# A change to a kernel

A Trainium2 kernel in raw Bass. Each change is traced through the code before it is run; then its result is given, and at the end why.

## The inputs

From the reference program:

~~~python
D_MODEL = 1024
BATCH = 1
SEQ = 256
DEPTH = 2
CHUNK = 64
N_META = 16
N_PAD = CHUNK - N_META
N_MIXERS = 2
RMS_EPS = 1e-6
L2_EPS = 1e-6
GDN_QK_HEADS = 8
GDN_V_HEADS = 16
GDN_HEAD_DIM = 128
GDN_CONV = 4
GDN_KEY_DIM = GDN_QK_HEADS * GDN_HEAD_DIM
GDN_VAL_DIM = GDN_V_HEADS * GDN_HEAD_DIM
GDN_QKV_DIM = 2 * GDN_KEY_DIM + GDN_VAL_DIM
GDN_IN = GDN_QKV_DIM + GDN_VAL_DIM + 2 * GDN_V_HEADS
ML_HEADS = 4
ML_QK_DIM = 128
ML_V_DIM = 256
ML_GATE_CAP = 15.0
ML_QK_TOT = ML_HEADS * ML_QK_DIM
ML_V_TOT = ML_HEADS * ML_V_DIM
ML_IN = 2 * ML_QK_TOT + 2 * ML_V_TOT + 2 * ML_HEADS
FFN_DIM = 2816
FFN_CONV = 3
N_GDN_LAYERS = (DEPTH + 1) // 2
N_ML_LAYERS = DEPTH // 2
DEPTH_2 = 1
MEM_LEN = 256
CHUNK_2 = 128
SG_GROUPS = 8
SG_GROUP_DIM = 64
SG_WIDTH = SG_GROUPS * SG_GROUP_DIM
MLA_HEADS = 8
MLA_NOPE = 64
MLA_ROPE = 32
MLA_V = 64
MLA_QK = MLA_NOPE + MLA_ROPE
MLA_Q_RANK = 384
MLA_KV_RANK = 256
MLA_WIDTH = MLA_HEADS * MLA_V
MEM_HEADS = 4
MEM_HEAD_DIM = 128
N_BRANCH = 3
def setup_inputs(seed=0):
    out = dict(first_inputs(seed))
    for name, value in second_inputs(seed + 1).items():
        if name != "x":
            out[name + "_2"] = value
    return out
def setup_inputs(seed=0):
    import zlib
    import numpy as np
    out = dict(_drawn_inputs(seed))
    spreads = {}
    factors = {'ffn_conv_b': 4.093,
     'ffn1_norm_2': 5.904,
     'mix_norm_2': 5.487,
     'b_gate_2': 8.0,
     'sg_ln_g_2': 22.352,
     'sg_ln_b_2': 47.763,
     'sg_b_2': 3.609,
     'mla_cq_norm_2': 8.0,
     'mla_ckv_norm_2': 8.0,
     'mla_q_norm_2': 8.0,
     'mla_k_norm_2': 8.0,
     'mem_norm_2': 8.0,
     'mem_q_norm_2': 8.0,
     'mem_k_norm_2': 8.0,
     'ffn2_norm_2': 6.057}
    for name, (base, spread) in spreads.items():
        noise = np.random.default_rng([zlib.crc32(name.encode()), seed]).standard_normal(out[name].shape)
        drawn = base * np.exp(spread * noise) if base else spread * noise
        out[name] = __import__('jax').numpy.asarray(drawn.astype(out[name].dtype))
    for name, factor in factors.items():
        out[name] = (out[name] * factor).astype(out[name].dtype)
    return out
~~~

## The kernel

This version passes the check below. Parts that the changes do not touch are left out, as marked.

~~~python
from contextlib import ExitStack
import numpy as np
import concourse.bass as bass
from concourse import mybir
F32 = mybir.dt.float32
F32R = mybir.dt.float32r
I32 = mybir.dt.int32
ALU = mybir.AluOpType
ACT = mybir.ActivationFunctionType
AX_X = mybir.AxisListType.X
P = 128
D = 1024
DB = D // P
SEQ = 256
META = 16
T = META + SEQ
TILES = [(0, META), (META, P), (META + P, P)]
HQ, HV = 8, 16
FF = 2816
FB = FF // P
ML_H = 4
MLA_H, NOPE, ROPE, QK = 8, 64, 32, 96
MEM_H = 4
EPS = 1e-6
NEG = -1e30
TWO_PI_HI = 6.28125
TWO_PI_LO = float(np.float32(2 * np.pi - 6.28125))
ROUND = 12582912.0
PI_IN = 3.1415925
SLOTS = 4
SLOT = 2048
SPLIT_SLOTS = 2
WORK = 23552
BANKS = 4
A_STEP = 384
A_AT = 17408
A2_AT = 18944
LIVE = META - 2
MIXED = (T, T - LIVE)
FED = (T, SEQ)
PHASES = [
    ("gdn_ba", 1, 1, 1, 8, False), ("gdn_qkv", 16, 2, 1, 16, True), ("gdn_z", 8, 2, 1, 16, True), ("gdn_out", 8, 1, 1, 16, True),
    ("up0", 22, 2, 1, 16, True), ("down0", 16, 1, 2, 11, True),
    ("ml_gates", 1, 1, 1, 8, False), ("ml_in", 12, 2, 1, 16, True), ("ml_out", 4, 2, 1, 16, True),
    ("up1", 22, 2, 1, 16, True), ("down1", 16, 1, 2, 11, True),
    ("up2", 22, 2, 1, 16, True), ("down2", 16, 1, 2, 11, True),
    ("in_uv", 4, 2, 1, 16, True), ("in_cq_kr", 2, 2, 1, 16, True), ("in_ckv", 1, 2, 1, 16, True), ("mem_k", 2, 2, 1, 16, False),
    ("in_qm", 2, 2, 1, 16, True),
    ("mla_q", 2, 4, 1, 12, False), ("mla_k", 1, 8, 1, 16, False), ("mla_v", 1, 2, 1, 8, False), ("mem_v", 2, 2, 1, 16, False),
    ("in_gates", 12, 2, 1, 16, True),
    ("branches", 8, 3, 1, 12, True), ("mix_out", 4, 2, 1, 16, True),
    ("up3", 22, 2, 1, 16, True), ("down3", 16, 1, 2, 11, True),
]
STORED = ["gdn_ba", "gdn_qkv", "gdn_z", "gdn_out", "up0", "down0", "ml_gates", "ml_in", "ml_out", "up1", "down1", "up2", "down2",
          "in_uv", "in_cq_kr", "in_qm", "in_ckv", "in_gates", "mla_q", "mla_k", "mla_v", "mem_k", "mem_v", "branches", "mix_out",
          "up3", "down3"]
CROSSED = ("down0", "down1", "down2")
WIDE = ("up2", "down2", "in_uv", "in_cq_kr", "in_ckv", "in_qm", "mix_out", "up3", "down3")
def part_of(ph, j):
    return (0, 2, 1, 3)[j] if ph.name in CROSSED and j < 4 else j
class Phase:
    def __init__(self, name, slabs, parts, per_product, blocks, split):
        self.name, self.slabs, self.parts, self.per_product, self.blocks, self.split = name, slabs, parts, per_product, blocks, split
        self.products = slabs * parts // per_product
        self.turn = SLOTS * per_product if parts < BANKS and per_product > 1 else SLOTS
def plan():
    out, slab, product, part = {}, 0, 0, 0
    for args in PHASES:
        ph = Phase(*args)
        ph.slab0, ph.product0, ph.part0 = slab, product, part
        slab += ph.slabs
        product += ph.products
        part += ph.slabs * ph.parts
        ph.end = product
        out[ph.name] = ph
    word = 0
    for name in STORED:
        ph = out[name]
        ph.word0 = word
        word += ph.slabs * ph.blocks * P * P
    return out, slab, word
PLAN, SLABS, STREAM_WORDS = plan()
RESIDUAL, HALVES_OF = ("down2", "mix_out", "down3"), {}
for _name in WIDE:
    HALVES_OF[_name] = sum(PLAN[_n].products for _n in HALVES_OF if (_n in RESIDUAL) == (_name in RESIDUAL))
SLAB_OF = [ph for ph in PLAN.values() for _ in range(ph.slabs)]
SPLITS = [n for n in range(SLABS) if SLAB_OF[n].split]
SPLIT_AT = {n: i for i, n in enumerate(SPLITS)}
def done_value(n):
    ph = SLAB_OF[n]
    return ph.part0 + (n - ph.slab0 + 1) * ph.parts
CONST_COLS, PARAM_COLS = {}, {}
def columns(table, sizes):
    at = 0
    for name, n in sizes:
        table[name] = (at, n)
        at += n
    return at
N_CONST = columns(CONST_COLS, [
    ("ident", P), ("ones", P), ("causal", T), ("level", 7 * P), ("rot", QK), ("inv_freq", 1),
    ("row_of", 31), ("score_mask", 3 * P), ("tri", P),
    ("l2_scale", 1), ("l2_eps", 1), ("eps", 1)])
N_PARAM = columns(PARAM_COLS, [
    ("norm_w", 8 * DB), ("gdn_conv", 32 * 4), ("ffn_conv", 2 * 2 * FB * 3), ("ffn_bias", 2 * 2 * FB),
    ("gdn_norm", 1), ("a_log", 1), ("dt_bias", 1), ("ml_gate_i", 1), ("ml_gate_f", 1), ("ml_norm", 8),
    ("ffn1_norm", DB), ("mix_norm", DB), ("ffn2_norm", DB), ("mem_norm", DB), ("b_gate", 24),
    ("sg_g", 4), ("sg_b", 4), ("cq_norm", 3), ("ckv_norm", 2), ("q_norm", 1), ("k_norm", 1),
    ("mq_norm", 1), ("mk_norm", 1)])
class Steps:
    def __init__(self, make_sem, counts):
        self.make_sem, self.counts, self.sems = make_sem, counts, {}
        self.pos, self.seen = {}, {}
    def sem(self, name):
        if name not in self.sems:
            self.sems[name] = self.make_sem(name)
        return self.sems[name]
    def begin(self, name):
        self.pos[name] = 0
    def inc(self, ins, name, step=None):
        self.pos[name] = self.pos.get(name, 0) + 1
        if step is not None:
            key = (name, step)
            assert self.seen.get(key, self.pos[name]) == self.pos[name], key
            self.seen[key] = self.pos[name]
        self.seen[name] = max(self.seen.get(name, 0), self.pos[name])
        return ins.then_inc(self.sem(name), 1)
    def value(self, name, step, turn=0):
        per = self.counts.get(name, 1)
        at = per if step == "last" else self.counts.get((name, step), 1)
        if self.counts and step != "last" and (name, step) not in self.counts:
            raise KeyError((name, step))
        return at if isinstance(turn, int) and turn == 0 else turn * per + at
    def at(self, name, step="last", turn=0):
        return self.sem(name), self.value(name, step, turn)
    def own(self, eng, name, turn=0):
        n = self.pos.get(name, 0)
        if n > 0:
            eng.wait_ge(self.sem(name), n if isinstance(turn, int) and turn == 0 else turn * self.counts.get(name, 1) + n)
def program(nc, x_t, meta_t, mem_t, positions, stream, consts, params, sg_w_t, sg_bias, out_t, counts):
    with ExitStack() as ctx:
        sem_list = []
        def make_sem(name):
            s = ctx.enter_context(nc.semaphore(name))
            sem_list.append(s)
            return s
        S = Steps(make_sem, counts)
        def sb(name, shape, dt=F32):
            return ctx.enter_context(nc.sbuf_tensor(name, shape, dt))
        ring = sb("ring", [P, SLOTS, SLOT])
        with nc.sbuf_tensor("w_spare", [P, 2 * SPLIT_SLOTS * SLOT], F32) as t:
            spare = t
        w_hi = sb("w_hi", [P, SPLIT_SLOTS, SLOT], F32R)
        w_lo = sb("w_lo", [P, SPLIT_SLOTS, SLOT], F32R)
        Cn = sb("consts_sb", [P, N_CONST])
        Pm = sb("params_sb", [P, N_PARAM])
        hs = sb("hs", [P, DB, T])
        a = sb("a", [P, DB, T])
        mix = sb("mix", [P, DB, T])
        sq = sb("sq", [P, DB, T])
        rs = sb("rs", [P, 2, T])
        with nc.sbuf_tensor("work_r", [P, WORK], F32R) as t:
            work_r = t
        work = sb("work", [P, WORK])
        ps = [ctx.enter_context(nc.psum_tensor(f"bank{i}", [P, 512], F32))[:, :] for i in range(8)]
        def cn(name, lo=0, n=None):
            at, size = CONST_COLS[name]
            return Cn[:, at + lo:at + lo + (size if n is None else n)]
        def pm(name, col=0):
# ... lines 169 to 184 left out
        class Unit:
# ... lines 186 to 191 left out
            def ready(self, eng, m=0):
                later = 1 if self.ph.name in CROSSED and self.at + m == 0 else 0
                eng.wait_ge(product_done, self.more + (self.ph.part0 + (self.at + m + 1) * self.ph.per_product + later))
            def bank(self, m=0):
                return ps[(self.ph.product0 + self.at + m) % BANKS]
            def free(self, ins, m=0):
                return ins.then_inc(bank_free[(self.ph.product0 + self.at + m) % BANKS], 1)
# ... lines 199 to 203 left out
        def split_slab(eng, which, s, ph=None, i=None):
# ... lines 205 to 208 left out
            if which == "hi":
# ... lines 210 to 212 left out
                eng.activation(w_hi[:, slot, 0:size], raw_w, ACT.Copy).then_inc(hi_done, 1)
# ... lines 214 to 216 left out
        def prepare(eng, which, name):
            first = SPLIT_AT[PLAN[name].slab0]
# ... lines 219 to 221 left out
        def each_product(eng, name, size, body, table=None, turns=None, split=None, late=None, lag=0, between=None,
                         split_last=False, begin=None, end=None, tail=None):
            ph = PLAN[name]
            per_turn = SLOTS * ph.parts // ph.per_product // size
            total = ph.products // size
            head = lag * size // ph.parts
# ... lines 228 to 247 left out
            def unit(j, i, per_turn_, end=None):
                if between is not None and j * size * ph.per_product % ph.parts == 0:
                    between(j * size * ph.per_product // ph.parts)
                body_first = split_last or begin == "body" and j == 0
                if body_first:
                    body(Unit(ph, size, j, i, per_turn_))
                if split_last and late is not None and j >= lag:
                    late(Unit(ph, size, j - lag, i, per_turn_))
# ... lines 256 to 262 left out
                if not body_first:
                    body(Unit(ph, size, j, i, per_turn_))
                if end == "body":
                    ahead(slabs[-1], None)
                if not split_last and late is not None and j >= lag:
                    late(Unit(ph, size, j - lag, i, per_turn_))
            for j in range(lag):
                unit(j, 0, 0)
            done = lag
            if turns >= 2:
                if table is not None:
                    eng.preload_act_table(table)
                with eng.Fori(0, turns) as i:
                    for j in range(lag, lag + per_turn):
# ... lines 277 to 284 left out
            for j in range(total - lag if late is not None else total, total):
                late(Unit(ph, size, j, 0, 0))
        def third_slab(eng, which, name):
            s = SPLIT_AT[PLAN[name].slab0] + SPLIT_SLOTS
# ... lines 289 to 293 left out
        def stream_pe(pe, name, x, n, between=None, lead=0, after_block=None, after_lead=None):
            ph = PLAN[name]
            kb = ph.blocks // ph.parts
            def slab(j, i, looped):
# ... lines 298 to 305 left out
                for m in range(ph.parts):
                    part = part_of(ph, j) if ph.parts == 1 else j * ph.parts + m
                    b = ph.product0 + part // ph.per_product
                    free = b // BANKS + 1
                    begins, ends = part % ph.per_product == 0, part % ph.per_product == ph.per_product - 1
                    if begins:
                        pe.wait_ge(bank_free[b % BANKS], i * (ph.turn * ph.parts // ph.per_product // BANKS) + free if looped else free)
# ... lines 313 to 368 left out
        def split_act(act, use, src, hi, blocks, n, ready=None):
            S.begin("x_hi")
            per = blocks // STEPS
            for i in range(STEPS):
                if ready is not None:
                    ready(per * i + per - 1)
                k = slice(per * i, per * i + per)
                S.inc(act.activation(hi[:, k, 0:n], src[:, k, 0:n], ACT.Copy), "x_hi", i)
# ... lines 377 to 383 left out
        def split_input(pe, hi, lo, n, arrive=None):
# ... lines 385 to 411 left out
        def norm_act(act, use, src, blocks, n, width, ready=None, kind="norm", table=True):
            if src is not None:
                for k in range(blocks):
                    if ready is not None:
                        ready(k)
# ... lines 417 to 460 left out
        def norm_dve(dve, use, n, src, gain, dst, blocks, add=None, kind="norm", after=None):
# ... lines 462 to 467 left out
            for k in range(blocks + (1 if after is None else 2)):
                if k < blocks:
                    S.inc(dve.scalar_tensor_tensor(out=dst(k), in0=src(k), scalar=gain(k), in1=rms_of[kind][:, 0, 0:n],
                                                   op0=ALU.mult, op1=ALU.mult), f"{kind}_dve", f"k{k}")
                if add is not None and 1 <= k <= blocks:
                    dve.wait_ge(*S.at(f"{kind}_dve", f"k{k - 1}", use))
                    S.inc(dve.tensor_tensor(add[1](k - 1), add[1](k - 1), dst(k - 1), ALU.add), "norm_add", k - 1)
# ... lines 475 to 477 left out
        def rown_squares(act, squares):
            for src, dst in squares:
                act.activation(dst, src, ACT.Square).then_inc(S.sem("rown_squares"), 1)
# ... lines 481 to 542 left out
        hid_hi, hid_lo = (area(i * FB * T, FB, T, of=work_r) for i in range(2))
        hid1_hi, hid1_lo = (area(i * FB * SEQ, FB, SEQ, of=work_r) for i in range(2))
        f_at = 2 * FB * T
# ... lines 546 to 572 left out
        BA = Unit(PLAN["gdn_ba"], 1, 0, 0, 0)
        def rows_raw_dve(dve):
            BA.ready(dve)
            S.inc(dve.tensor_tensor(row[R_BETA], BA.bank()[0:HV, 0:T], rs[0:HV, 0, :], ALU.mult), "rows_dve", "raw")
            BA.free(dve.tensor_tensor(row[R_Z], BA.bank()[32:32 + HV, 0:T], rs[32:32 + HV, 0, :], ALU.mult))
# ... lines 578 to 625 left out
        at, n = PARAM_COLS["gdn_conv"]
        gdn_taps = Pm[:, at:at + n].rearrange("p (b t) -> p b t", t=4)
        def qkv_act(act):
            def project(un):
                act.wait_ge(*S.at("qkv_dve", turn=un.u))
                act.wait_ge(*S.at("qkv_act", turn=un.u))
                un.ready(act)
                act.activation(raw_c[:, un.j % 4, 3:T + 3], un.bank()[:, 0:T], ACT.Copy)
                un.free(act.activation(conv_y[:, un.j % 4, :], un.bank()[:, 0:T], ACT.Copy, scale=gdn_taps[:, un.u, 3:4]))
            def silu(un):
                S.begin("qkv_act")
                act.wait_ge(*S.at("qkv_dve", turn=un.u + CONV_AHEAD))
                S.inc(act.activation(qkv[:, un.u, :], conv_y[:, un.j % 4, :], ACT.Silu), "qkv_act", "silu")
# ... lines 639 to 652 left out
            each_product(act, "gdn_qkv", 1, project, split="hi", late=silu, lag=2, between=beside)
        def qkv_dve(dve):
            def body(un):
# ... lines 656 to 678 left out
            each_product(dve, "gdn_qkv", 1, body, split="lo", between=beside)
# ... lines 680 to 692 left out
        def bank(c, i):
            return ps[4 * (c % 2) + i]
# ... lines 695 to 772 left out
                inc(dve.tensor_copy(St0[:, 4 * b:4 * b + 4, :], tile4(ps[b])), "S" if b else None)
# ... lines 774 to 776 left out
        def first_act(act):
            inc = lambda ins, step=None: S.inc(ins, "first_act", step)
            act.wait_ge(*S.at("first_pe", "X"))
            inc(act.activation(c0["X"], ps[7][0:META, 256:512].rearrange("p (a b) -> p a b", b=META), ACT.Copy), "X")
            for l in range(1, L0):
                act.wait_ge(*S.at("first_pe", f"Y{l}"))
                inc(act.activation(c0["Y"], ps[7][0:META, 0:256].rearrange("p (a b) -> p a b", b=META), ACT.Copy), f"Y{l}")
            act.wait_ge(*S.at("first_pe", "vn"))
            for b in range(4):
                inc(act.activation(vb0[0:META, 4 * b:4 * b + 4, :], tile4(ps[2 + b][0:META, :]), ACT.Copy), "vn" if b == 3 else None)
            ahead_exp(act, 0)
            act.wait_ge(*S.at("first_pe", "S"))
            for b in (2, 3):
                inc(act.activation(St0[:, 4 * b:4 * b + 4, :], tile4(ps[b]), ACT.Copy), "S" if b == 3 else None)
            act.wait_ge(*S.at("first_pe", "o"))
            inc(act.activation(qkv[:, 16:32, 0:META], ps[6][:, 0:256].rearrange("p (a b) -> p a b", b=META), ACT.Copy), "o")
# ... lines 793 to 868 left out
        def ahead_v(act, t):
            S.begin("ahead_act")
            v = work[:, 16 * T:32 * T].rearrange("p (g h t) -> p g h t", h=4, t=T)[:, t, :, META:T]
            S.inc(act.activation(vs[:, :, META:T], v, ACT.Copy), "ahead_act", "v")
# ... lines 873 to 952 left out
            inc(dve.tensor_tensor(St2, St2, tile4(bank(1, 3)), ALU.add), "S")
        def group_act(act, g, last):
# ... lines 955 to 957 left out
            for c in CHUNKS:
                B = buf[c]
                act.wait_ge(*S.at("scan_pe", f"tok{c}", g))
                for h in range(4):
                    ins = act.activation(B["vb"][:, h, :], bank(c, 1)[:, h * P:(h + 1) * P], ACT.Copy, scale=cv[:, c, 0, g, h:h + 1])
                inc(ins, f"vb{c}")
                act.wait_ge(*S.at("scan_pe", f"X{c}", g))
                inc(act.activation(B["X"], tile4(bank(c, 2)), ACT.Copy), f"X{c}")
                act.wait_ge(*S.at("scan_pe", f"Y{c}.1", g))
                inc(act.activation(buf[c]["Y"], tile4(bank(c, 0)), ACT.Copy), f"Y{c}.1")
            for l in range(1, L1):
                for c in CHUNKS if l > 1 else ():
                    act.wait_ge(*S.at("scan_pe", f"Y{c}.{l}", g))
                    inc(act.activation(buf[c]["Y"], tile4(bank(c, 0)), ACT.Copy), f"Y{c}.{l}")
                for c in CHUNKS if l < TOP else ():
                    act.wait_ge(*S.at("scan_pe", f"X{c}.{l}", g))
                    inc(act.activation(buf[c]["X"], tile4(bank(c, 1)), ACT.Copy), f"X{c}.{l}")
                if l == 3 and not last:
                    ahead_v(act, g + 1)
            for c in CHUNKS:
                act.wait_ge(*S.at("scan_pe", f"wT{c}", g))
                inc(act.activation(buf[c]["Am"], tile4(bank(c, 0)), ACT.Copy), f"wT{c}")
            for c in CHUNKS:
                t0, n = TILES[c]
                act.wait_ge(*S.at("scan_pe", f"vn{c}", g))
                inc(act.activation(buf[c]["X"], tile4(bank(c, 1)), ACT.Copy), f"vn{c}")
# ... lines 984 to 986 left out
                dst = work[:, 16 * T:32 * T].rearrange("p (g h t) -> p g h t", h=4, t=T)[:, g, :, t0:t0 + n]
                ins = act.activation(dst, tile4(bank(c, 2)), ACT.Copy)
# ... lines 989 to 1114 left out
        def gate_act(act):
            def body(un):
                un.ready(act)
                act.wait_ge(*S.at("gate_dve", turn=un.u))
                un.free(act.activation(zs[:, un.j % 4, :], un.bank()[:, 0:T], ACT.Silu))
            def high(un):
# ... lines 1121 to 1123 left out
                ins = act.activation(O_HI[:, un.u, :], qkv[:, 16 + un.u, :], ACT.Copy)
                if un.u % 2:
                    S.inc(ins, "x_hi", un.u // 2)
            each_product(act, "gdn_z", 1, body, split="hi", late=high, lag=4, turns=0)
        def gate_dve(dve):
            def body(un):
# ... lines 1130 to 1144 left out
            each_product(dve, "gdn_z", 1, nothing, split="lo", late=body, lag=2, turns=0)
            low(6)
            low(7)
        def evac_mix_act(act, name, n):
            def body(un):
                un.ready(act)
                square(act, un.j, un.bank()[:, 0:n], n)
                un.free(act.activation(mix[:, un.j, 0:n], un.bank()[:, 0:n], ACT.Copy))
            act.preload_act_table(ACT.Sqrt)
            each_product(act, name, 1, body, turns=0, split="hi", end="hold")
        def mix_was_read(eng, name):
            for j in range(4, 8):
                Unit(PLAN[name], 1, j, 0, 0).was_read(eng)
# ... lines 1158 to 1162 left out
        def conv_up_act(act, layer):
            taps, bias = ffn_params(layer)
            w = FED[layer]
            def project(un):
                p2 = un.j % 2
                act.wait_ge(*S.at("up_pool", turn=un.u + FB * layer))
# ... lines 1169 to 1173 left out
            def silu(un):
                S.begin("up_act")
                act.wait_ge(*S.at("up_dve", turn=un.u + FB * layer + 2))
                act.wait_ge(*S.at("up_pool", turn=un.u + FB * layer))
                S.inc(act.activation(silu_g[un.j % 2][:, 0:w], y_gu[un.j % 2][:, 0, 0:w], ACT.Silu), "up_act")
            each_product(act, f"up{layer}", 2, project, ACT.Silu, split="hi", late=silu, lag=1,
                         tail=lambda: third_slab(act, "hi", f"down{layer}"))
        def conv_up_dve(dve, layer):
            taps, bias = ffn_params(layer)
            n, w, at = MIXED[layer], FED[layer], (2, 0)[layer]
            def body(un):
                p2 = un.j % 2
                dve.wait_ge(*S.at("up_tap", turn=un.u + FB * layer))
                dve.wait_ge(*S.at("up_dve", turn=un.u + FB * layer))
                for m in range(2):
                    un.ready(dve, m)
                    un.free(dve.tensor_tensor(raw[p2][:, m, at:at + n], un.bank(m)[:, 0:n], rs[:, 0, 0:n], ALU.mult), m)
            def late(un):
                p2 = un.j % 2
                S.begin("up_dve")
                for t in range(2):
                    if t:
                        S.own(dve, "up_dve", un.u + FB * layer + 2)
                    for m in range(2):
                        if t == 0:
                            dve.wait_ge(*S.at("up_tap", m, turn=un.u + FB * layer + 2))
                        y = y_gu[p2][:, m, 0:w]
                        S.inc(dve.scalar_tensor_tensor(out=y, in0=raw[p2][:, m, t:t + w], scalar=taps[:, un.u, m, t:t + 1], in1=y,
                                                       op0=ALU.mult, op1=ALU.add), "up_dve")
            each_product(dve, f"up{layer}", 2, body, split="lo", late=late, lag=1, split_last=True)
        def conv_up_pool(pool, layer):
            w, hi, lo = FED[layer], (hid_hi, hid1_hi)[layer], (hid_lo, hid1_lo)[layer]
            def body(un):
# ... lines 1207 to 1215 left out
            each_product(pool, f"up{layer}", 2, body)
        MG = Unit(PLAN["ml_gates"], 1, 0, 0, 0)
# ... lines 1218 to 1232 left out
        def ml_rows_dve(dve):
            inc = lambda ins, step=None: S.inc(ins, "mlr_dve", step)
            own = lambda: S.own(dve, "mlr_dve")
            MG.ready(dve)
            inc(dve.tensor_tensor(mrow[M_LI], MG.bank()[0:ML_H, 0:T], rs[0:ML_H, 0, 0:T], ALU.mult))
            MG.free(dve.tensor_tensor(mrow[M_T], MG.bank()[32:32 + ML_H, 0:T], rs[32:32 + ML_H, 0, 0:T], ALU.mult))
# ... lines 1239 to 1287 left out
        def ml_in_act(act):
            def body(un):
# ... lines 1290 to 1304 left out
            each_product(act, "ml_in", 1, body, turns=0, split="hi", between=between, end="hold")
        def ml_in_dve(dve):
            def body(un):
                un.ready(dve)
                un.free(dve.tensor_tensor(mlT[:, un.u, :], un.bank()[:, 0:T], rs[:, 0, 0:T], ALU.mult))
# ... lines 1310 to 1314 left out
            each_product(dve, "ml_in", 1, body, turns=0, split="lo", between=between, begin="body", end="hold")
# ... lines 1316 to 1332 left out
        def ml_values_act(act, c):
            t0, n = TILES[c]
            for q in range(2):
                act.wait_ge(*S.at("ml_pe", f"v{c}.{q}"))
                S.inc(act.activation(v_tok[0:n, c, 4 * q:4 * q + 4, :], tile4(ps[4 + 2 * (c % 2) + q][0:n, :]), ACT.Copy), "ml_act", f"v{c}.{q}")
        def ml_read(eng, last):
            for j in range(last - 4, last):
                Unit(PLAN["ml_in"], 1, j, 0, 0).was_read(eng)
# ... lines 1341 to 1383 left out
        def ml_act(act):
# ... lines 1385 to 1387 left out
            def squares(h):
# ... lines 1389 to 1393 left out
                for m in range(2):
                    inc(act.activation(hT[:, 2 * h + m, :], ml_bank(h, 1 + m)[:, 0:T], ACT.Copy), f"raw{h}" if m else None)
# ... lines 1396 to 1400 left out
            def high(h):
                for k in (2 * h, 2 * h + 1):
                    act.wait_ge(*S.at("mln_dve", k))
                    S.inc(act.activation(ML_HI[:, k, 0:MIXED[1]], hT[:, k, LIVE:T], ACT.Copy), "x_hi", k)
# ... lines 1405 to 1422 left out
                    w = Wt[h][c][0:n, :]
                    inc(dve.scalar_tensor_tensor(out=w, in0=ml_scores(h, c)[0:n, :], scalar=P ** -0.5, in1=w, op0=ALU.mult, op1=ALU.mult),
                        f"P{h}.{c}")
            def denominator(h):
                dve.wait_ge(*S.at("ml_pe", f"num{h}"))
                if h >= 2:
                    dve.wait_ge(*S.at("ml_act", f"den_sq{h - 2}"))
                d, dn = den[h % 2][:, 0, :], ml_bank(h, 3)[:, 0:T]
                inc(dve.scalar_tensor_tensor(out=d, in0=dn, scalar=-1.0, in1=bc2[:, 1, h, :], op0=ALU.mult, op1=ALU.max))
                own()
                inc(dve.tensor_tensor(d, d, dn, ALU.max), f"den{h}")
            def scale(h):
                dve.wait_ge(*S.at("ml_act", f"root{h}"))
                inc(dve.reciprocal(mrms[:, h, :], mrms[:, h, :]))
                own()
                dve.wait_ge(*S.at("mlg_pool", h))
                for k in (2 * h, 2 * h + 1):
                    S.inc(dve.scalar_tensor_tensor(out=hT[:, k, LIVE:T], in0=mlT[:, 16 + k, LIVE:T], scalar=pm("ml_norm", k), in1=mrms[:, h, LIVE:T],
                                                   op0=ALU.mult, op1=ALU.mult), "mln_dve", k)
            def low(h):
                for k in (2 * h, 2 * h + 1):
                    dve.wait_ge(*S.at("x_hi", k, 5))
                    S.inc(dve.tensor_tensor(ML_LO[:, k, 0:MIXED[1]], hT[:, k, LIVE:T], ML_HI[:, k, 0:MIXED[1]].bitcast(F32), ALU.subtract), "x_lo", k)
            weights(0)
            weights(1)
            prepare(dve, "lo", "ml_out")
            denominator(0)
            denominator(1)
            scale(0)
            weights(2)
            scale(1)
            weights(3)
            S.begin("x_lo")
            low(0)
            low(1)
            denominator(2)
            denominator(3)
            scale(2)
            low(2)
            scale(3)
            low(3)
        h2 = hs[:, :, META:T]
        memn = area(4096, DB, SEQ)
        mem_sq0 = area(0, DB, SEQ)
        kmem = mix[:, :, :].rearrange("p a b -> p (a b)")[:, 0:1024].rearrange("p (a b) -> p a b", b=SEQ)
        vmem = mix[:, :, :].rearrange("p a b -> p (a b)")[:, 1024:2048].rearrange("p (a b) -> p a b", b=512)
        keep_at = 6144
        hid2 = area(keep_at, FB, 2 * SEQ, of=work_r)
        hid2_hi, hid2_lo = hid2[:, :, 0:SEQ], hid2[:, :, SEQ:2 * SEQ]
        sg2 = [area(keep_at + 2 * FB * SEQ + i * SEQ, SEQ) for i in range(4)]
        h2_new = mix[:, 0:4, 0:SEQ]
        def mem_pool(pool):
            pool.wait_ge(*S.at("norm_add", 7, 3))
            pool.dma_start(memn, mem_t.rearrange("(k p) t -> p k t", p=P)).then_inc(S.sem("mem_in"), 16)
            pool.wait_ge(S.sem("mem_in"), 16)
            for k in range(DB):
                S.inc(pool.tensor_tensor(mem_sq0[:, k, :], memn[:, k, :], memn[:, k, :], ALU.mult), "mem_squares")
            for k in range(1, DB):
                S.own(pool, "mem_squares")
                S.inc(pool.tensor_tensor(mem_sq0[:, 0, :], mem_sq0[:, 0, :], mem_sq0[:, k, :], ALU.add), "mem_squares")
        def mem_norm_pe(pe):
            pe.wait_ge(*S.at("mem_squares"))
            S.inc(pe.matmul(stat["mem"][:, 0:SEQ], ones, mem_sq0[:, 0, :], start=True, stop=True), "mem_pe", "sums")
        def mem_k_act(act, products):
            for j in products:
                un = Unit(PLAN["mem_k"], 1, j, 0, 0)
                un.ready(act)
                un.free(act.activation(kmem[:, j, :], un.bank()[:, 0:SEQ], ACT.Copy))
        def mem_v_act(act):
            for j in range(4):
                un = Unit(PLAN["mem_v"], 1, j, 0, 0)
                un.ready(act)
                un.free(act.activation(vmem[:, j % 2, j // 2 * SEQ:(j // 2 + 1) * SEQ], un.bank()[:, 0:SEQ], ACT.Copy))
        def mem_v_pe(pe, j):
            ph = PLAN["mem_v"]
            n, b = ph.slab0 + j // 2, ph.product0 + j
            pe.wait_ge(weights_in[n % SLOTS], 16 * (n // SLOTS + 1))
            pe.wait_ge(bank_free[b % BANKS], b // BANKS + 1)
            for k in range(8):
                mm = pe.matmul(ps[b % BANKS][:, 0:SEQ], memn[:, k, j % 2 * P:(j % 2 + 1) * P], ring[:, n % SLOTS, k * SEQ:(k + 1) * SEQ],
# ... lines 1503 to 1524 stand in the diff
                dve.wait_ge(*S.at("up_silu", turn=turn(un)))
                S.inc(dve.tensor_tensor(h2_new[:, un.j % 4, :], h2_new[:, un.j % 4, :], sg2[un.j % 4], ALU.mult), "up_hid")
            each_product(dve, name, 2, body, split="lo", late=late, lag=1, split_last=True)
        def up_pool2(pool, name):
            def body(un):
                turn = un.u + (FB if name == "up3" else 0) + 4
                h = h2_new[:, un.j % 4, :]
                pool.wait_ge(*S.at("up_hid", turn=un.u + (FB if name == "up3" else 0)))
                S.begin("hid_pool")
                S.inc(pool.tensor_copy(hid2_hi[:, un.u, :], h), "hid_pool")
                S.own(pool, "hid_pool", turn)
                S.inc(pool.tensor_tensor(hid2_lo[:, un.u, :], h, hid2_hi[:, un.u, :].bitcast(F32), ALU.subtract), "hid_pool")
            each_product(pool, name, 2, body)
        input_of = {SEQ: (h2, A2_HI, A2_LO), MIXED[1]: (hs[:, :, LIVE:T], A_HI, A_LO), T: (hs, A_HI, A_LO)}
        def input_act(act, k, gain_of, n=SEQ, whole=None):
            src, hi, lo = input_of[n]
            if k == 0:
                S.begin("x_hi")
            S.inc(act.activation(hi[:, k, 0:n], src[:, k, 0:n], ACT.Copy, scale=gain_of(k)), "x_hi", k)
            if whole is not None:
                S.inc(act.activation(whole[:, k, 0:n], src[:, k, 0:n], ACT.Copy, scale=gain_of(k)), "whole_input", k)
            square(act, k, src[:, k, 0:n], n, "pre")
        def input_dve(dve, k, use, gain_of, n=SEQ):
            src, hi, lo = input_of[n]
            if k == 0:
                S.begin("x_lo")
            dve.wait_ge(*S.at("x_hi", k, use))
            S.inc(dve.scalar_tensor_tensor(out=lo[:, k, 0:n], in0=src[:, k, 0:n], scalar=gain_of(k), in1=hi[:, k, 0:n].bitcast(F32),
                                           op0=ALU.mult, op1=ALU.subtract), "x_lo", k)
        def input_scale_dve(dve, use, n=SEQ):
            S.begin("pre_dve")
            dve.wait_ge(*S.at("pre_act", "rms", use))
            S.inc(dve.reciprocal(rs[:, 0, 0:n], rs[:, 1, 0:n]), "pre_dve", "rstd")
            S.own(dve, "pre_dve", use)
        def hidden_arrives(pe, sem, turn0):
            def arrive(k):
                if k == 0:
                    pe.wait_ge(*S.at(sem, turn=turn0 + FB - 4))
                elif k > FB - 4:
                    pe.wait_ge(*S.at(sem, turn=turn0 + k))
            return arrive
        def hidden_input(pe, hi, lo, n, sem, turn0):
            return split_input(pe, hi, lo, n, hidden_arrives(pe, sem, turn0))
        def add_halves(dve, un, m, dst):
            S.begin("halves")
            turn = HALVES_OF[un.ph.name] + un.at + un.more + m if isinstance(un.more, int) else un.more + (HALVES_OF[un.ph.name] + un.at + m)
            S.inc(dve.tensor_copy(dst, un.bank(m)[:, SEQ:2 * SEQ]), "halves")
            S.own(dve, "halves", turn)
            S.inc(dve.tensor_tensor(dst, dst, un.bank(m)[:, 0:SEQ], ALU.add), "halves")
            S.own(dve, "halves", turn)
        def summed_dve(dve, un, m, dst):
            add_halves(dve, un, m, dst)
            un.free(dve.tensor_tensor(dst, dst, scale2, ALU.mult), m)
        def residual_dve(dve, un, scale):
            dst = h2[:, un.u, :]
            S.begin("added")
            turn = HALVES_OF[un.ph.name] + un.at + un.more if isinstance(un.more, int) else un.more + (HALVES_OF[un.ph.name] + un.at)
            S.inc(dve.scalar_tensor_tensor(out=dst, in0=un.bank()[:, SEQ:2 * SEQ], scalar=scale, in1=dst, op0=ALU.mult, op1=ALU.add), "added")
            S.own(dve, "added", turn)
            un.free(dve.scalar_tensor_tensor(out=dst, in0=un.bank()[:, 0:SEQ], scalar=scale, in1=dst, op0=ALU.mult, op1=ALU.add))
        def down_dve(dve, name, late=None):
            each_product(dve, name, 1, lambda un: (
                un.ready(dve), residual_dve(dve, un, 0.5)),
                split="lo", late=late, lag=1 if late else 0, turns=0 if late else None, end="hold" if late else None)
        def residual_input_act(act, name, gain_of):
            each_product(act, name, 1, lambda un: (un.was_read(act), input_act(act, un.j, gain_of)), turns=0, split="hi", end="hold")
        def phase_read(eng, name, upto=None):
            ph = PLAN[name]
            total = ph.products if upto is None else upto
            for j in range(max(0, total - 4), total):
                Unit(ph, 1, j, 0, 0).was_read(eng)
        u_at = 6144
        cqT = area(u_at + 2048, 4, SEQ)
        qmT = area(u_at + 3072, MEM_H, SEQ)
        ckvT = area(u_at + 4096, 2, SEQ)
        gate_at = u_at + 4608
        gat = area(gate_at, 3, DB, SEQ)
        br_at = gate_at + 6144
        yT = [area(br_at, 4, SEQ), area(4096, 4, SEQ), area(5120, 4, SEQ)]
        uT = yT[0]
# ... lines 1605 to 1619 left out
        def project_dve(dve, name, dst):
            each_product(dve, name, 1, lambda un: (
                un.ready(dve), summed_dve(dve, un, 0, dst(un.j))), turns=0, split="lo")
        def uv_act(act):
            def body(un):
# ... lines 1625 to 1627 left out
            each_product(act, "in_uv", 1, body, turns=0, split="hi", begin="split")
# ... lines 1629 to 1671 left out
        def sg_tok_act(act):
            for c in range(2):
                act.wait_ge(*S.at("sg_pe", f"tok{c}"))
                S.inc(act.activation(sg_tok[:, c, :], ps[6 + c], ACT.Copy), "sg_act", f"tok{c}")
# ... lines 1676 to 1744 left out
        MQ, MK, MV = PLAN["mla_q"], PLAN["mla_k"], PLAN["mla_v"]
# ... lines 1746 to 1765 left out
        def mla_q_act(act):
            for h in range(8):
                un = Unit(MQ, 1, h, 0, 0)
                un.ready(act)
                S.inc(act.activation(sq_q[0:QK, h, :], un.bank()[0:QK, 0:SEQ], ACT.Square), "mla_act")
                un.free(act.activation(qk16[0:QK, h, :], un.bank()[0:QK, 0:SEQ], ACT.Identity, scale=pm("q_norm")[0:QK, :]))
# ... lines 1772 to 1777 left out
        def mla_v_act(act):
            act.wait_ge(*S.at("sg_dve", "y3"))
            for c in range(2):
                un = Unit(MV, 1, c, 0, 0)
                un.ready(act)
                un.free(act.activation(vtk[:, c, :], un.bank(), ACT.Copy))
        def mla_k_dve(dve):
            dve.wait_ge(*S.at("rown_act", "root", 2))
            for h in range(8):
                un = Unit(MK, 1, h, 0, 0)
                un.ready(dve)
                un.free(dve.tensor_tensor(qk16[0:QK, 8 + h, :], un.bank()[0:QK, 0:SEQ], cqT[0:QK, 3, :], ALU.add))
# ... lines 1790 to 1818 left out
        def mem_rows_dve(dve):
            for h in range(4):
                Unit(PLAN["in_qm"], 1, h, 0, 0).was_read(dve)
# ... lines 1822 to 1906 left out
        def turn_act(act, h):
            act.wait_ge(*S.at("att_pe", f"t{h}"))
            if head(h)[0]:
                S.inc(act.activation(probT[h % 2][:, 0:SEQ], ps[6][:, 0:SEQ], ACT.Copy), "att_act")
                S.inc(act.activation(probT[h % 2][:, SEQ + P:2 * SEQ], ps[6][:, SEQ + P:2 * SEQ], ACT.Copy), "att_act", f"pt{h}")
            else:
                S.inc(act.activation(probT[h % 2], ps[6], ACT.Copy), "att_act", f"pt{h}")
        def values_act(act, h):
            act.wait_ge(*S.at("att_pe", f"pv{h}"))
            o, dst = head(h)[-1]
            S.inc(act.activation(dst, o, ACT.Copy), "att_act", f"o{h}")
# ... lines 1918 to 1931 left out
        def gates_act(act):
# ... lines 1933 to 1947 left out
            each_product(act, "in_gates", 1, nothing, split="hi", between=between)
# ... lines 1949 to 1956 left out
        def gates_dve(dve):
# ... lines 1958 to 1961 left out
            each_product(dve, "in_gates", 1, lambda un: (
                un.ready(dve), un.free(dve.tensor_tensor(gat[:, un.j // DB, un.j % DB, :], un.bank()[:, 0:SEQ], scale2, ALU.mult))),
# ... lines 1964 to 1970 left out
        def split_branch_act(act, m):
            S.inc(act.activation(Y_HI[:, 4 * m:4 * m + 4, :], yT[m], ACT.Copy), "y_hi", m)
# ... lines 1973 to 1976 left out
        def branches_dve(dve):
            def body(un):
# ... lines 1979 to 1981 left out
                for m in range(3):
                    un.ready(dve, m)
                    dve.wait_ge(*S.at("gate_act", f"gate{c}"))
                    un.free(dve.tensor_tensor(merged[:, c, :] if m == 0 else gated[c % 2][m - 1], un.bank(m)[:, 0:SEQ], gat[:, m, c, :],
                                              ALU.mult), m)
            each_product(dve, "branches", 3, body, turns=0, split="lo", split_last=True)
        def branches_pool(pool):
            for c in range(8):
                un = Unit(PLAN["branches"], 3, c, 0, 0)
# ... lines 1991 to 1996 left out
        def mix_out_dve(dve):
            each_product(dve, "mix_out", 1, lambda un: (
                un.ready(dve), residual_dve(dve, un, 1.0)),
                split="lo", late=lambda un: input_dve(dve, un.j, 10, gain("ffn2_norm")), lag=1, turns=0, end="hold")
# ... lines 2001 to 2008 left out
        def _(sp):
# ... lines 2010 to 2026 left out
            phase_read(sp, "down3")
# ... lines 2028 to 2030 left out
        def _(pool):
# ... lines 2032 to 2043 left out
            up_pool2(pool, "up2")
            square_sums_pool(pool, 4, "pre", 4, SEQ)
            phase_read(pool, "down2")
# ... lines 2047 to 2051 left out
            up_pool2(pool, "up3")
        @block.scalar
        def _(act):
# ... lines 2055 to 2062 left out
            for k in range(DB):
                S.inc(act.activation(mix[:, k, :], hs[:, k, :], ACT.Copy, scale=pm("norm_w", k)), "ba_input", k)
# ... lines 2065 to 2068 left out
            for k in range(DB):
# ... lines 2070 to 2072 left out
                S.inc(act.activation(A_HI[:, k, 0:T], a[:, k, :], ACT.Copy), "x_hi", k)
# ... lines 2074 to 2084 left out
            for layer in range(2):
# ... lines 2086 to 2097 left out
                prepare(act, "hi", f"up{layer}")
# ... lines 2099 to 2104 left out
            prepare(act, "hi", "up2")
# ... lines 2106 to 2109 left out
            up_act(act, "up2")
            norm_act(act, 0, None, 8, SEQ, D, kind="mem")
            residual_input_act(act, "down2", gain("mix_norm"))
# ... lines 2113 to 2118 left out
            each_product(act, "in_cq_kr", 1, nothing, turns=0, split="hi")
# ... lines 2120 to 2123 left out
            each_product(act, "in_ckv", 1, nothing, turns=0, split="hi")
# ... lines 2125 to 2132 left out
            each_product(act, "in_qm", 1, nothing, turns=0, split="hi")
# ... lines 2134 to 2146 left out
            each_product(act, "branches", 3, nothing, split="hi")
            split_act(act, 9, merged, M_HI, 8, SEQ, ready=lambda k: act.wait_ge(*S.at("merge_pool", k)))
            residual_input_act(act, "mix_out", gain("ffn2_norm"))
            prepare(act, "hi", "up3")
            norm_act(act, 5, None, 8, SEQ, D, kind="pre")
            up_act(act, "up3")
            each_product(act, "down3", 1, nothing, split="hi")
        @block.vector
        def _(dve):
# ... lines 2156 to 2163 left out
            dve.memset(rs[:, 0, 36:40], 0.0).then_inc(S.sem("hid_pool"), 4 * 2)
# ... lines 2165 to 2172 left out
            dve.wait_ge(S.sem("hid_pool"), 8)
# ... lines 2174 to 2200 left out
            each_product(dve, "gdn_out", 1, nothing, turns=0, split="lo", end="hold")
            for layer in range(2):
                if layer:
# ... lines 2204 to 2207 left out
                    each_product(dve, "ml_out", 1, nothing, turns=0, split="lo", end="hold")
# ... lines 2209 to 2216 left out
                prepare(dve, "lo", f"up{layer}")
# ... lines 2218 to 2221 left out
                each_product(dve, f"down{layer}", 1, nothing, turns=0, split="lo", end="hold")
# ... lines 2223 to 2226 left out
                prepare(dve, "lo", "up2" if layer else "ml_in")
            input_scale_dve(dve, 3)
            up_dve(dve, "up2")
            third_slab(dve, "lo", "down2")
            norm_dve(dve, 0, SEQ, lambda k: memn[:, k, :], gain("mem_norm"), lambda k: memn[:, k, :], 8, kind="mem")
            down_dve(dve, "down2", lambda un: input_dve(dve, un.j, 8, gain("mix_norm")))
# ... lines 2233 to 2264 left out
            prepare(dve, "lo", "up3")
            input_scale_dve(dve, 5)
            up_dve(dve, "up3")
            down_dve(dve, "down3")
        @block.tensor
        def _(pe):
# ... lines 2271 to 2275 left out
            def gates_block(k):
                ph = PLAN["ml_gates"]
# ... lines 2278 to 2297 left out
            for layer in range(2):
# ... lines 2299 to 2306 left out
                stream_pe(pe, f"up{layer}", a_parts(3 + 3 * layer, n), n, lead=1, after_block=lambda k: input_sum_pe(pe, 2 * layer, k, n))
                hidden = hidden_input(pe, (hid_hi, hid1_hi)[layer], (hid_lo, hid1_lo)[layer], FED[layer], "up_pool", FB * layer + 2)
# ... lines 2309 to 2311 left out
            stream_pe(pe, "up2", a2_parts(7), SEQ, lead=1, after_block=lambda k: input_sum_pe(pe, 3, k))
            mem_norm_pe(pe)
            stream_pe(pe, "down2", wide_input(hid2, hidden_arrives(pe, "hid_pool", 4)), SEQ)
# ... lines 2315 to 2355 left out
            stream_pe(pe, "mix_out", wide_input(M2, by_step(pe, 9)), SEQ)
            stream_pe(pe, "up3", a2_parts(10), SEQ, lead=1, after_lead=lambda: norm_pooled_pe(pe, 5, "pre", 5, SEQ))
            stream_pe(pe, "down3", wide_input(hid2, hidden_arrives(pe, "hid_pool", FB + 4)), SEQ)
    return S.seen
def stream_layout(w):
# ... lines 2361 to 2370 left out
        for at, src in places:
            out[:, at:at + src.shape[1]] = src
        return out
    def ffn(up, down):
        g, u = split(up[:, :FF]), split(up[:, FF:])
        cat([b for pair in zip(g, u) for b in pair], DB, 2)
        cat([c[r:r + FF // 2] for c in split(down) for r in (0, FF // 2)], FB // 2, 1)
# ... lines 2378 to 2417 left out
        at, n = CONST_COLS[name]
# ... lines 2419 to 2450 left out
def param_layout(w):
    p = np.zeros((P, N_PARAM), np.float32)
    def put(name, v):
        at, n = PARAM_COLS[name]
# ... lines 2455 to 2460 left out
    put("ffn_conv", w["ffn_conv_w"].reshape(2, 3, 2, FB, P).transpose(4, 0, 3, 2, 1).reshape(P, -1))
    put("ffn_bias", w["ffn_conv_b"].reshape(2, 2, FB, P).transpose(3, 0, 2, 1).reshape(P, -1))
# ... lines 2463 to 2500 left out
~~~

## The check

Each version is built for the chip and then run in the instruction-level simulator with its race detector on. The run must end, and the outputs must be finite and agree with the reference within bounds. A version can fail by a data race, a semaphore race, a deadlock, NaN or inf, wrong values, a read of memory that it has not written, or a refusal by the build. The simulator fills memory that was never written with NaN and refuses most reads of bytes that still belong to an earlier tile.

## Change 1, to the kernel above

~~~diff
--- before.py
+++ after.py
@@ -1503,22 +1503,36 @@
                                start=(k == 0), stop=(k == 7))
             mm.then_inc(product_done, 1)
         scale2 = rs[:, 0, 0:SEQ]
+        def summed_up_dve(dve, un, turn, m, dst):
+            if m == 0:
+                S.begin("up_sum")
+            dve.wait_ge(*S.at("lo_half", m, turn=turn))
+            S.inc(dve.tensor_tensor(dst, dst, un.bank(m)[:, 0:SEQ], ALU.add), "up_sum")
+            S.own(dve, "up_sum", turn)
+            un.free(dve.tensor_tensor(dst, dst, scale2, ALU.mult), m)
         def up_act(act, name):
+            turn = lambda un: un.u + (FB if name == "up3" else 0)
             def body(un):
+                S.begin("lo_half")
+                act.wait_ge(*S.at("hid_pool", turn=turn(un)))
+                for m in range(2):
+                    un.ready(act, m)
+                    dst = h2_new[:, un.j % 4, :] if m else sg2[un.j % 4]
+                    S.inc(act.activation(dst, un.bank(m)[:, SEQ:2 * SEQ], ACT.Copy), "lo_half", m)
+            def late(un):
                 un.was_read(act, 0)
                 S.begin("up_silu")
                 S.inc(act.activation(sg2[un.j % 4], sg2[un.j % 4], ACT.Silu), "up_silu")
-            each_product(act, name, 2, body, ACT.Silu, split="hi", lag=1)
+            each_product(act, name, 2, body, ACT.Silu, split="hi", late=late, lag=1, split_last=True)
             if name == "up2":
                 third_slab(act, "hi", "down2")
         def up_dve(dve, name):
             turn = lambda un: un.u + (FB if name == "up3" else 0)
             def body(un):
                 un.ready(dve, 0)
-                summed_dve(dve, un, 0, sg2[un.j % 4])
+                summed_up_dve(dve, un, turn(un), 0, sg2[un.j % 4])
                 un.ready(dve, 1)
-                dve.wait_ge(*S.at("hid_pool", turn=turn(un)))
-                summed_dve(dve, un, 1, h2_new[:, un.j % 4, :])
+                summed_up_dve(dve, un, turn(un), 1, h2_new[:, un.j % 4, :])
             def late(un):
                 S.begin("up_hid")
                 un.was_read(dve, 1)
~~~

### Trace

**Step 1. The hunks.** There is one hunk.
- New `summed_up_dve`: semaphores `lo_half` and `up_sum`, lower half of a product's bank, `dst`, and `un.free`.
- `up_act`: `body` now waits on `hid_pool` and both products, and copies the upper half of each bank to `sg2[j % 4]` or `h2_new[:, j % 4, :]`. The Silu moves to `late`, with `lag=1` and `split_last=True`.
- `up_dve`: `summed_dve` becomes `summed_up_dve` for both products, and its `hid_pool` wait is removed.
- Not edited: `WIDE`, `HALVES_OF`, `add_halves`, `summed_dve`, `project_dve`, `residual_dve`.

**Step 2. Does `lo_half` count correctly?** `S.begin("lo_half")` resets the position per unit, and m = 0, 1 increment with steps 0 and 1. The recorded count is 2 per unit. The wait `S.at("lo_half", m, turn=turn)` asks for `turn*2 + m + 1`:
- up2 unit 0: 1 and 2.
- Unit 10: 21 and 22.
- Unit 21: 43 and 44.
- up3 unit 0 (turn 22): 45 and 46.

The scalar queue supplies exactly 2 per unit, 44 in up2. The counts meet.

**Step 3. Does `up_sum` count correctly?** `begin` runs only at m == 0, so positions are 1 and then 2. `S.own(dve, "up_sum", turn)` asks for `2*turn + 1`, then `2*turn + 2`. Unit 0 waits 1, 2; unit 21 waits 43, 44; up3 unit 0 waits 45, 46. The wait also covers the same-engine read-after-write on `dst`, which the Trainium skill's VectorE page says the drain does not make safe. Closed.

**Step 4. PSUM: do two engines meet in one bank?** The activation reads bank m columns 256:512 after `un.ready(act, m)`. The vector add reads columns 0:256 of the same bank only after `wait_ge(lo_half, m)`, which is attached to that activation. While the vector engine reads bank 0 of the unit, the scalar engine may read bank 1 or the next unit's banks, which differ by `% BANKS`. The skill's PSUM page makes even two reads of one bank and quadrant collide, so the semaphore is what closes this. `un.free` comes after the multiply, hence after both readers, so the tensor engine's `bank_free` wait covers the activation too.

**Step 5. Are `sg2` and `h2_new` free when the scalar engine writes them?** Unit 4 reuses slot 0. The wait `S.at("hid_pool", turn=4)` is 4*2+2 = 10. The memset gives 8, and pool unit 0 brings it to 10 with the subtraction that last reads `h2_new`. That pool unit waited for `up_hid`, so the vector multiply reading `sg2[0]` is finished as well. Unit 21 waits 44, which is 8 + 2*18, so unit 17 is done, which is the same slot 1. Units 0 to 3 wait 2 to 8 and are met by the memset.

For unit 0, `mix` was last read by the norm feeding up2. A product is done only after its input, made after `norm_add`, so `un.ready` orders that read. Closed.

**Step 6. Does the new scalar order block itself?** On the scalar queue the order is `body(1)`, `late(0)`, then a split. `body(1)` needs products 2 and 3 and `hid_pool` 4. `late(0)` needs product 0's bank freed, which the vector engine does after `lo_half` 1, already issued. `body(4)` needs pool unit 0, which needs `up_silu` from `late(0)`, issued three units earlier. No cycle appears. The inside of `each_product` is partly left out; the vector call already uses the same `split_last` and `late` form.

**Step 7. Operands.** An activation Copy from a PSUM fp32 bank to fp32 SBUF is legal on ScalarE. Each add takes one PSUM input and one SBUF input, and the multiply takes two SBUF inputs. All start at partition 0.

**Step 8. What leaves with the removed calls?** `summed_dve` calls `add_halves`, which does `S.begin("halves")`, two `S.inc(..., "halves")` and two `S.own(dve, "halves", turn)`. Previously up2 made 44 such calls (22 units, m = 0, 1), giving 88 increments of `halves`. Now up2 and up3 give none. Does any later waiter still count them?

The turn is `HALVES_OF[un.ph.name] + un.at + ...`. The table is built from the unedited `WIDE = ("up2", "down2", "in_uv", "in_cq_kr", ...)`, summing `PLAN[_n].products` over earlier names of the same residual class:
- up2: 0.
- down2, residual: 0.
- in_uv: 44, because up2 has 22*2/1 = 44 products.
- in_cq_kr: 44 + 8 = 52. in_ckv: 52 + 4 = 56. in_qm: 56 + 2 = 58.

**Step 9. Following the wait.** Two increments per call make the recorded count of `halves` 2. After up2, `halves` stands at 0. At the first remaining `summed_dve`:
- If it is in_uv product 0, it increments `halves` to 1, then `S.own` waits for 44*2 + 1 = 89.
- If it is in_cq_kr product 0 through `project_dve`, it waits for 52*2 + 1 = 105.

All printed increments of `halves` are in `add_halves`, on this same vector queue, behind the wait. The queue is in order, so nothing can raise it. The calls to `project_dve` and the in_uv body are left out, but every non-residual name after up2 has an offset of at least 44, so any call of `summed_dve` hangs.

**Step 10. Is anything else shifted?** `residual_dve` uses `added`, whose offsets come only from residual names, so down2 proceeds normally. The former up3 turn of `halves` has no waiter left.

**Step 11. Weighing.** The up2 traffic itself holds: slots, banks and the two new semaphores agree. The stale `HALVES_OF` offset is certain on every schedule, since `S.own` in `add_halves` asks for 89 or more when one increment has been made. The forecast is that the run goes through up2 and down2 and then stops, with the vector engine waiting on `halves` in the first projection after them. No race, wrong value or uninitialised read is met earlier in the printed lines.

Verdict before the run: it deadlocks (chance of passing: 3 in 100).

### Result

The version deadlocked.

~~~text
DeadlockException: Deadlock detected!
simulate(): machine quiescent with 20 timeline(s) still parked — deadlock:
  core 0 I-1206: parked on SemWait { wait: SyncWait { sync_type: semaphore, id: 121, ant_name: Some("rown_dve"), wait_mode: sem_ge_imm, wait_value: Some(3), wait_reg: None }, receive_overhead_ns: 8 }
  core 0 I-13374: parked on SemWait { wait: SyncWait { sync_type: semaphore, id: 114, ant_name: Some("lo_done"), wait_mode: sem_ge_imm, wait_value: Some(165), wait_reg: None }, receive_overhead_ns: 12 }
  core 0 I-3577: parked on SemWait { wait: SyncWait { sync_type: semaphore, id: 107, ant_name: Some("bank_free2"), wait_mode: sem_ge_imm, wait_value: Some(63), wait_reg: None }, receive_overhead_ns: 8 }
  core 0 I-394: parked on SemWait { wait: SyncWait { sync_type: semaphore, id: 114, ant_name: Some("lo_done"), wait_mode: sem_ge_imm, wait_value: Some(165), wait_reg: None }, receive_overhead_ns: 0 }
  core 0 I-6470: parked on SemWait { wait: SyncWait { sync_type: semaphore, id: 211, ant_name: Some("halves"), wait_mode: sem_ge_imm, wait_value: Some(89), wait_reg: None }, receive_overhead_ns: 7 }
[cut]
~~~

## Trying a fix

Steps 8 and 9 found this fault. The printed message parks a wait for `halves` at 89, which is 44*2 + 1: `HALVES_OF["in_uv"]` still counts the 44 `up2` products whose `add_halves` calls are gone. The offset has to drop them.

~~~diff
--- before.py
+++ after.py
@@ -83,5 +83,5 @@
 RESIDUAL, HALVES_OF = ("down2", "mix_out", "down3"), {}
 for _name in WIDE:
-    HALVES_OF[_name] = sum(PLAN[_n].products for _n in HALVES_OF if (_n in RESIDUAL) == (_name in RESIDUAL))
+    HALVES_OF[_name] = sum(PLAN[_n].products for _n in HALVES_OF if _n not in ("up2", "up3") and (_n in RESIDUAL) == (_name in RESIDUAL))
 SLAB_OF = [ph for ph in PLAN.values() for _ in range(ph.slabs)]
 SPLITS = [n for n in range(SLABS) if SLAB_OF[n].split]
~~~

The offsets become 0, 8, 12 and 14 for `in_uv`, `in_cq_kr`, `in_ckv` and `in_qm`, so the first projection waits for `halves` at 1 and then 2, as incremented. The residual offsets and `WIDE` stay as they were. The remaining risk is `up3`, which the stopped run never reached: the scalar engine now writes `sg2` and `h2_new` there, but `un.ready` and the `hid_pool` wait should order it. A pass is expected. Chance of passing: 88 in 100.

The patched version passed the check.

The pass confirms the new offsets and that up3, where the scalar engine now writes `sg2` and `h2_new`, runs to its end; the patched version was not run on a chip. The patch cures the fault: it adds no wait and gives up no part of the change. `WIDE` and the table's keys stay as they were. The printed lines show no other place to mend.

## Why change 1 failed

The deciding rule is from the code: where each call of a helper makes one turn of a semaphore, as `add_halves` does for `halves`, the turn offset of its own wait must equal the calls that really incremented the semaphore before. In the passing kernel, up2's calls of `summed_dve` supplied the increments that the table counts, and that protected these same lines.

A chip would hang too (not run): the Trainium skill calls the VectorE queue strict FIFO (PSUM — Partial Sum Buffer) and names an unsatisfiable semaphore wait as a cause of hangs (Debugging Trainium Hangs).

The trace in hindsight. Steps 8 and 9 decided it and hold. Step 9 left open which call comes first; the parked value points to in_uv product 0, whose call of `project_dve` is left out. Step 5's claim about the last read of `mix` and step 6's view of `each_product` rest partly on left-out lines; the patched version keeps that code and passes, which agrees with both. No second fault showed.

To carry over. When a change adds or takes away calls of a helper that increments a semaphore, recompute every table of turn offsets that counts those calls, and test the first later wait against the increments really made.
